# A change to a kernel

A Trainium2 kernel in raw Bass. Each change is traced through the code before it is run; then its result is given, and at the end why.

## The inputs

From the reference program:

~~~python
D_MODEL = 1024
BATCH = 1
SEQ = 256
DEPTH = 2
GRID_W = 64
CTX_LEN = 256
N_MIXERS = 2
N_A = (DEPTH + 1) // 2
N_B = DEPTH // 2
D_MIX = D_MODEL
CHUNK = 128
CM_GROUPS = 8
CM_GROUP_DIM = D_MIX // CM_GROUPS
SSM_GROUP = 16
SSM_GROUPS = D_MIX // SSM_GROUP
SSM_STATE = 64
PEER_HEADS = 8
PEER_KEYS = 128
PEER_EXPERTS = PEER_KEYS * PEER_KEYS
PEER_TOPK = 16
PEER_DKEY = 512
PEER_DHALF = PEER_DKEY // 2
PEER_BLOCK = 128
N_MOD = 6
EPS = 1e-6
CHUNK_2 = 64
QBLOCK = 128
N_A_2 = DEPTH // 2
N_B_2 = DEPTH - N_A_2
FOX_HEADS = 16
FOX_HEAD_DIM = 64
FOX_WIDTH = FOX_HEADS * FOX_HEAD_DIM
MLA_HEADS = 16
MLA_NOPE = 128
MLA_ROPE = 64
MLA_V = 128
KV_LORA = 256
Q_LORA = 768
ROPE_THETA = 10000.0
D_FF = 2816
CONV_W = 3
_drawn_inputs = setup_inputs
def setup_inputs(seed=0):
    out = dict(first_inputs(seed))
    for name, value in second_inputs(seed + 1).items():
        if name != "x":
            out[name + "_2"] = value
    return out
def setup_inputs(seed=0):
    import zlib
    import numpy as np
    out = dict(_drawn_inputs(seed))
    spreads = {}
    factors = {'ctx': 8.0,
     'c_ctx': 8.0,
     'ada_b': 2.832,
     'norm1_g': 7.885,
     'norm2_g': 8.0,
     'final_g': 2.759,
     'cm_ln_g': 8.0,
     'cm_ln_b': 8.0,
     'cm_b_s': 8.0,
     'ssm_lam_re': 8.0,
     'ssm_lam_im': 3.269,
     'ssm_log_step': 4.484,
     'ssm_b_re': 4.671,
     'ssm_b_im': 4.797,
     'ssm_c_re': 4.796,
     'ssm_c_im': 4.724,
     'peer_w_q': 3.276,
     'peer_keys': 3.295,
     'peer_u': 3.658,
     'peer_v': 3.252,
     'fox_norm_2': 8.0,
     'kv_in_norm_2': 8.0,
     'kv_norm_2': 8.0,
     'mla_norm_2': 8.0,
     'q_norm_2': 8.0,
     'ffn_norm_2': 4.926,
     'ffn_conv_b_2': 8.0,
     'final_norm_2': 2.839}
    for name, (base, spread) in spreads.items():
        noise = np.random.default_rng([zlib.crc32(name.encode()), seed]).standard_normal(out[name].shape)
        drawn = base * np.exp(spread * noise) if base else spread * noise
        out[name] = __import__('jax').numpy.asarray(drawn.astype(out[name].dtype))
    for name, factor in factors.items():
        out[name] = (out[name] * factor).astype(out[name].dtype)
    return out
~~~

## The kernel

This version passes the check below. Parts that the changes do not touch are left out, as marked.

~~~python
import math
from contextlib import ExitStack
import numpy as np
import concourse.bass as bass
from concourse import mybir
ALU = mybir.AluOpType
ACT = mybir.ActivationFunctionType
F32 = mybir.dt.float32
U32 = mybir.dt.uint32
F22 = mybir.dt.float32r
HIGH = 0xFFFFF000
AX_X = mybir.AxisListType.X
ds = bass.ds
P = 128
D = 1024
# ... lines 16 to 21 left out
GRID_W = 64
BLK = 2048
COLS = BLK // KT
SLOTS = 4
HEADS, KEYS, TOPK, DHALF = 8, 128, 16, 256
EXPERTS = KEYS * KEYS
RING = 8
GROUPS, GDIM, STATE = 64, 16, 64
# ... lines 30 to 33 left out
FOX_H, FOX_D = 16, 64
MLA_H, NOPE, ROPE, VD = 16, 128, 64, 128
# ... lines 36 to 46 left out
C_ID, C_TRI, C_FOX, C_MLA, C_COS, C_SIN, C_IOTA = 0, 128, 512, 896, 1280, 1536, 1792
# ... lines 48 to 50 left out
    def __init__(self, sem, credit=0):
        self.sem, self.total, self.credit = sem, credit, credit
# ... lines 53 to 58 left out
        self.sem, self.n, self.it, self.per = sem, 0, None, 0
    def link(self, eng, ins):
        self.n += 1
        ins.then_inc(self.sem, 1)
        eng.wait_ge(self.sem, self.n if self.it is None else self.it * self.per + self.n)
# ... lines 64 to 72 left out
def program(nc, t):
    with ExitStack() as ctx:
# ... lines 75 to 88 left out
        CON = sb("CON", [P, C_ALL])
        SM = sb("SM", [P, 512])
        with nc.sbuf_tensor("AR", [P, 30208], F32) as whole_arena:
            AR = whole_arena
# ... lines 93 to 97 left out
        PS = ctx.enter_context(nc.psum_tensor("PS", [P, 8, 512], F32))
# ... lines 99 to 104 left out
        def view(off, *dims):
            n = int(np.prod(dims))
            assert off + n <= 30208
            ap = AR[:, off:off + n]
            if len(dims) == 2:
                return ap.rearrange("p (a b) -> p a b", a=dims[0])
            if len(dims) == 3:
                return ap.rearrange("p (a b c) -> p a b c", a=dims[0], b=dims[1])
            if len(dims) == 4:
                return ap.rearrange("p (a b c d) -> p a b c d", a=dims[0], b=dims[1], c=dims[2])
            return ap
        IDENT = CON[:, C_ID:C_ID + P]
        TRI = CON[:, C_TRI:C_TRI + 3 * P]
        FOX_MASK, MLA_MASK = CON[:, C_FOX:C_FOX + 3 * P], CON[:, C_MLA:C_MLA + 3 * P]
        COS, SIN = CON[:, C_COS:C_COS + SEQ], CON[:, C_SIN:C_SIN + SEQ]
        IOTA = CON[:, C_IOTA:C_IOTA + TOPK]
# ... lines 121 to 142 left out
        def load(slot, n, src, cols=BLK):
            sp.wait_ge(w_used[slot], n + 1)
            sp.dma_start(W[:, slot, 0:cols], src).then_inc(w_full[slot], 16)
# ... lines 146 to 153 left out
        SUMSQ, VAR, STD, RSTD = (SM[:, 4 + 4 * i:8 + 4 * i] for i in range(4))
        def norm(src, tbs, gain=None, mod=None, dst=None, width=D, junk=None, out_ht=True, ht_off=0, grow=None, keep=False):
# ... lines 156 to 193 left out
            def dve_():
# ... lines 195 to 202 left out
                for i, tb in enumerate(tbs):
# ... lines 204 to 206 left out
                    mul = AR[:, mod[i][1]:mod[i][1] + D] if mod else grow
                    one = v.scalar_tensor_tensor(dst(tb), src(tb), RSTD[:, i:i + 1], mul, ALU.mult, ALU.mult)
                    if mod:
                        dve.link(v, one)
                        one = v.tensor_tensor(dst(tb), dst(tb), AR[:, mod[i][0]:mod[i][0] + D], ALU.add)
                    one.then_inc(n_h.sem, 1)
            def pe_():
                if not out_ht:
                    return
                for i, tb in enumerate(tbs):
                    pe.wait_ge(n_h.sem, hh + i + 1)
                    for q in range(halves):
# ... lines 219 to 224 left out
                        for k in range(m):
                            mm = pe.transpose(PS[:, 4 + b % 4, k * P:(k + 1) * P],
                                              dst(tb)[:, (4 * q + k) * P:(4 * q + k + 1) * P], IDENT)
# ... lines 228 to 232 left out
        def turn(src, tbs, kt, ready, ready_at, dst):
# ... lines 234 to 236 left out
            def pe_():
                for i, tb in enumerate(tbs):
                    pe.wait_ge(ready, ready_at(i))
                    for q in range(halves):
                        b = i * halves + q
                        pe.wait_ge(n_ht.sem, ht + max(0, b - 3))
                        for k in range(4):
                            mm = pe.transpose(PS[:, 4 + b % 4, k * P:(k + 1) * P],
                                              src(tb)[:, (4 * q + k) * P:(4 * q + k + 1) * P], IDENT)
# ... lines 246 to 253 left out
        def linear(w, nblk, ntb, lhs, evac, unroll=4, ht_at=None, kt=KT):
# ... lines 255 to 257 left out
            cols = BLK // kt
# ... lines 259 to 262 left out
            def bank(s, tb):
                return PS[:, (s % 2) * 2 + tb // 2, (tb % 2) * cols:(tb % 2 + 1) * cols]
            def pe_():
# ... lines 266 to 268 left out
                with pe.Fori(0, rounds) as r:
                    for s in range(unroll):
                        pe.wait_ge(w_full[s], (r + uw[s] + 1) * 16)
                        pe.wait_ge(sums_taken.sem, r * (unroll * ntb) + (st + (s - 1) * ntb))
                        for tb in range(ntb):
                            for k in range(kt):
                                mm = pe.matmul(bank(s, tb), lhs(k, tb), W[:, s, k * cols:(k + 1) * cols],
# ... lines 276 to 293 left out
        def add_gated(gate_of, ntb, tmp, cols=COLS):
            def evac(blk, tb, sums):
                dst = XA[:, tb, ds(blk * cols, cols)]
                if gate_of is None:
                    return v.tensor_tensor(dst, dst, sums, ALU.add)
                half = tmp[:, tb % 2, :]
                dve.link(v, v.tensor_tensor(half, sums, AR[:, ds(blk * cols + gate_of(tb), cols)], ALU.mult))
# ... lines 301 to 312 left out
        Z = view(FILL, 2, 2 * D)
        GATE1 = view(FILL + 4 * D, D)
        TMPO = view(FILL + 3 * D, 2, 2 * COLS)
        BS = SM[:, 504:512]
# ... lines 317 to 372 left out
        class Norm:
# ... lines 374 to 382 left out
            def load(self, eng):
                first = self.which * 3 * D
                rows_ = mod_scr[self.layer, self.who, first:first + 2 * D]
                eng.dma_start(AR[:, FILL:FILL + 2 * D], row(rows_)).then_inc(self.rows_in.sem, 16)
# ... lines 387 to 425 left out
            def pe(self, which=(0, 1)):
                for b in range(2 * which[0], 2 * which[-1] + 2):
# ... lines 428 to 431 left out
                    for k in range(4):
                        mm = pe.transpose(PS[:, self.banks[b % len(self.banks)], k * P:(k + 1) * P],
                                          H[:, self.tbs[i], (4 * q + k) * P:(4 * q + k + 1) * P], IDENT)
                    mm.then_inc(n_turned.sem, 1)
        sum_done, var_done, v_done, mix_done, mixed, added = (Signal(sem("cm_" + n)) for n in ("sum", "var", "v", "spatial", "mixed", "added"))
        class Mixer:
# ... lines 438 to 498 left out
            def pe_turn(self):
                for j in range(2):
                    for q in range(2):
# ... lines 502 to 505 left out
                        for k in range(4):
                            at = D + (4 * q + k) * P
                            mm = pe.transpose(self.bank(i)[:, k * P:(k + 1) * P], Z[:, j, at:at + P], IDENT)
# ... lines 509 to 583 left out
            def dve_mix(self):
                v.wait_ge(bs_in, 32)
                for j in range(2):
                    for q in range(2):
                        yield from until("dve", self.mix_row + 2 * (2 * j + q) + 3)
                        v.wait_ge(sums_taken.sem, self.tk + 8 + 2 * j + q + 1)
                        for h in range(4):
                            g_ = 4 * q + h
                            u = Z[:, j, D + g_ * P:D + (g_ + 1) * P]
                            one = v.scalar_tensor_tensor(u, Z[:, j, g_ * P:(g_ + 1) * P], BS[:, g_:g_ + 1], u, ALU.add, ALU.mult)
                        one.then_inc(mixed.sem, 1)
                v.sem_inc(w_used[3], 1)
            def dve_out(self, b):
# ... lines 597 to 600 left out
                cols = slice(b * COLS, (b + 1) * COLS)
                gate = GATE1[:, cols].unsqueeze(1).to_broadcast([P, 2, COLS])
                dst = XA[:, self.tbs[0]:self.tbs[0] + 2, cols]
                part = TMPO[:, b % 2, :].rearrange("p (t c) -> p t c", t=2)
                dve.link(v, v.tensor_tensor(part, part, gate, ALU.mult))
# ... lines 606 to 612 left out
        class Matrices:
            def __init__(self):
# ... lines 615 to 638 left out
                assert at[0] <= 2 * RING * D
# ... lines 640 to 680 left out
            def pe(self, c):
                MIN, CST = self.MIN[c % 2], self.CST[c % 2]
                pe.wait_ge(self.min_done, c + 1)
                for half in range(2):
                    if c + half:
                        pe.wait_ge(self.mt_saved, 2 * c + half)
                    for b in range(CG):
                        i, r = (half * CG + b) // 2, b % 2
                        mm = pe.transpose(PS[:, 2 + b // 4, (b % 4) * P:(b % 4 + 1) * P], MIN[:, r, i, :], IDENT)
# ... lines 690 to 698 left out
            def link(ins):
                dve.link(v, ins)
# ... lines 701 to 746 left out
                L(v.tensor_tensor(X1, A_I, LR, ALU.mult))
                L(v.tensor_tensor(X2, K, LI, ALU.mult))
                L(v.tensor_tensor(X1, X1, X2, ALU.subtract))
                L(v.tensor_tensor(self.CO_I, X1, DEN, ALU.mult))
                def over_c(x):
                    return x[:, 0, :].unsqueeze(2).to_broadcast([P, GROUPS, GDIM])
                drain(self.cmul(self.BBR, self.BBI, over_c(self.CO_R), over_c(self.CO_I), self.BR, self.BI, self.T1, self.T2))
            def dve_powers_of(self):
                L, X1, X2, A_R, A_I, PR, PI = self.link, self.X1, self.X2, self.A_R, self.A_I, self.PR, self.PI
                L(v.memset(PR[:, 0], 1.0))
                L(v.memset(PI[:, 0], 0.0))
                L(v.tensor_copy(PR[:, 1], A_R[:, 0]))
                L(v.tensor_copy(PI[:, 1], A_I[:, 0]))
                for n in range(2, T8 + 1):
                    drain(self.cmul(PR[:, n], PI[:, n], PR[:, n - 1], PI[:, n - 1], A_R[:, 0], A_I[:, 0], X1[:, 0], X2[:, 0]))
                for src, i_, o_ in ((PR, self.INR, self.OUTR), (PI, self.INI, self.OUTI)):
                    v.tensor_copy(i_[0:64], src[0:64, T8 - 1::-1, :])
                    v.tensor_copy(o_[0:64], src[0:64, T8:0:-1, :])
                    v.tensor_copy(i_[64:P], src[64:P, 0:T8, :])
                    L(v.tensor_copy(o_[64:P], src[64:P, 1:T8 + 1, :]))
                for r in range(2):
                    L(v.tensor_copy(A8R[:, r, :], PR[:, T8]))
                L(v.tensor_copy(A8S[:, 1, :], PI[:, T8]))
                v.tensor_scalar(A8S[:, 0, :], PI[:, T8], -1.0, None, ALU.mult).then_inc(self.a8_done, 1)
                for x in self.CST:
                    L(v.memset(x, 0.0))
            def dve(self):
                shape = [P, CG, T8, GDIM]
                def by_step(x, c):
                    return x[:, :, c * CG:(c + 1) * CG].rearrange("p s g -> p g s").unsqueeze(3).to_broadcast(shape)
                def by_group(x, c):
                    return x[:, c * CG:(c + 1) * CG, :].unsqueeze(2).to_broadcast(shape)
                def tile(x):
                    return x.rearrange("p g (s c) -> p g s c", s=T8)
                t1, t2 = (x.rearrange("p (g s) c -> p g s c", g=CG) for x in (self.T1, self.T2))
                for c in range(NCH):
                    MIN, CST, MOUT = self.MIN[c % 2], self.CST[c % 2], self.MOUT[c % 2]
                    if c > 1:
                        v.wait_ge(self.k_sums, c - 1)
                    yield from self.cmul(tile(MIN[:, 0]), tile(MIN[:, 1]), by_step(self.INR, c), by_step(self.INI, c),
                                         by_group(self.BBR, c), by_group(self.BBI, c), t1, t2)
                    for d in range(2):
                        half, cols = slice(d * STATE, (d + 1) * STATE), slice(d * GDIM, (d + 1) * GDIM)
                        v.tensor_copy(CST[half, 0, :, cols], self.CR[half, c * CG:(c + 1) * CG, :])
                        last = v.tensor_scalar(CST[half, 1, :, cols], self.CI[half, c * CG:(c + 1) * CG, :], -1.0, None, ALU.mult)
                    last.then_inc(self.min_done, 1)
                    yield
                    if c > 1:
                        v.wait_ge(self.mout_out, (c - 1) * 16)
                    o_r, o_i, c_r, c_i = by_step(self.OUTR, c), by_step(self.OUTI, c), by_group(self.CR, c), by_group(self.CI, c)
                    v.tensor_tensor(t1, o_r, c_r, ALU.mult)
                    yield
                    self.link(v.tensor_tensor(t2, o_i, c_i, ALU.mult))
                    yield
                    self.link(v.tensor_tensor(tile(MOUT[:, 0]), t1, t2, ALU.subtract))
                    yield
                    self.link(v.tensor_tensor(t2, o_i, c_r, ALU.mult))
                    yield
                    self.link(v.tensor_tensor(t1, o_r, c_i, ALU.mult))
                    yield
                    self.link(v.scalar_tensor_tensor(tile(MOUT[:, 1]), t1, -1.0, t2, ALU.mult, ALU.subtract))
                    v.memset(SM[:, 502:503], 0.0).then_inc(self.mout_done, 1)
                    yield
        uv_full = [sem(f"uv_full{s}") for s in range(RING)]
        u_used, v_used = Signal(sem("u_used")), Signal(sem("v_used"), RING)
        key_in = [sem(f"key_in{s}") for s in range(2)]
        q_saved, q_sums = Signal(sem("q_saved"), 2), Signal(sem("q_sums"))
        s_sums, s_saved = Signal(sem("s_sums")), Signal(sem("s_saved"))
        ids_ready, top_shift, exp_done = Signal(sem("ids_ready")), Signal(sem("top_shift")), Signal(sem("exp_done"))
        gelu_done, w_ready, diag_ready = Signal(sem("gelu_done")), Signal(sem("w_ready")), Signal(sem("diag_ready"))
        gate_ready = Signal(sem("gate_ready"))
        y_taken = Signal(sem("y_taken"), 2)
        ring_use = [0]
        key_use = [0]
        no_fill = iter(())
        class Peer:
            UV = view(0, RING, 2 * D)
            KEY = view(16384, 2, 4, KEYS)
            QT = view(17408, 4, 2 * P)
            S = view(18432, 2, 2, KEYS)
# ... lines 827 to 833 stand in the diff
            TS, EX = view(21840, 2, TOPK), view(21872, 2, TOPK)
            NTOP, SUM = view(21904, 2), view(21908, 2)
            TV, IXF, TAB, K12 = (SM[:, 64 + 32 * i:64 + 32 * (i + 1)].rearrange("p (h k) -> p h k", h=2) for i in range(4))
            TI = SM[:, 192:224].bitcast(U32).rearrange("p (h k) -> p h k", h=2)
            TABU = SM[:, 224:256].bitcast(U32).rearrange("p (h k) -> p h k", h=2)
            TC = SM[:, 272:288].bitcast(U32)
            RSUM = SM[:, 306:307]
            ACTV = SM[:, 308:340].rearrange("p (t k) -> p t k", t=2)
            GELU = SM[:, 372:404].rearrange("p (t k) -> p t k", t=2)
            GATE = SM[:, 436:468].rearrange("p (t k) -> p t k", t=2)
            WGT = SM[:, 340:372].rearrange("p (t k) -> p t k", t=2)
            Q_ROWS, SCORE_ROW, LEAD, DIAG_LEAD = 26, 29, 2, 1
            def __init__(self, layer, streams, ht_at):
                self.layer, self.streams, self.ht_at = layer, streams, ht_at
                self.heads = HEADS * len(streams)
                self.units = 2 * self.heads
                self.rows = self.units * TOPK
                self.rb = ring_use[0]
                ring_use[0] += self.rows // RING
                self.kb = key_use[0]
                key_use[0] += self.heads // 2
                self.n_q = [(use(0), use(1)) for _ in range(self.heads)]
                self.uu, self.vu = u_used.plan(self.rows), v_used.plan(self.rows)
                self.qs, self.qm = q_saved.plan(4 * self.heads), q_sums.plan(2 * self.heads)
                self.sm, self.sv = s_sums.plan(self.heads), s_saved.plan(self.heads)
                self.ir, self.tsh, self.ed = ids_ready.plan(self.units), top_shift.plan(self.units), exp_done.plan(self.units)
                self.gd, self.wr, self.dr = gelu_done.plan(self.rows), w_ready.plan(self.rows), diag_ready.plan(self.rows)
                self.gr = gate_ready.plan(self.units)
                self.yt = y_taken.plan(self.units)
            def tb(self, u):
                return self.streams[u // (2 * HEADS)][0][u % 2]
            def first_tb(self, s):
                return self.streams[s // HEADS][0][0]
            def load_key(self, s):
                if s > 1:
                    sp.wait_ge(s_sums.sem, self.sm + s - 1)
                elif self.sm:
                    sp.wait_ge(s_sums.sem, self.sm)
                sp.dma_start(self.KEY[:, s % 2], t["peer_keys"][self.layer, :, s % HEADS].rearrange("p a b k -> p (a b) k")
                             ).then_inc(key_in[s % 2], 16)
            def load_query(self, s, half):
                load(half, self.n_q[s][half], t[f"peer_w_q{self.layer}"][(s % HEADS) * 2 + half])
            def sync(self, fill):
                for s in range(3):
                    self.load_key(s)
                    for half in range(2):
                        self.load_query(s, half)
                for s in range(self.heads):
                    for i in range(2 * TOPK):
                        now["sp"] = s * 2 * TOPK + i
                        next(fill, None)
                        if s + 3 < self.heads:
                            if i == 1:
                                self.load_key(s + 3)
                            if i in (self.Q_ROWS // 2 + 2, self.Q_ROWS + 1):
                                self.load_query(s + 3, int(i > self.Q_ROWS))
                now["sp"] = DONE
                drain(fill)
            def queries(self, s):
                first = self.first_tb(s) * P
                for j in range(4):
                    if j % 2 == 0:
                        pe.wait_ge(w_full[j // 2], (self.n_q[s][j // 2] + 1) * 16)
                    pe.wait_ge(q_saved.sem, self.qs + 4 * s + j - 1)
                    for k in range(KT):
                        mm = pe.matmul(PS[:, j % 2, 0:2 * P], W[:, j // 2, k * COLS + (j % 2) * P:k * COLS + (j % 2 + 1) * P],
                                       HT[:, k, first:first + 2 * P], start=(k == 0), stop=(k == KT - 1))
                        if k == KT - 1:
                            mm.then_inc(w_used[j // 2] if j % 2 else q_sums.sem, 1)
                        yield
            def scores(self, s):
                pe.wait_ge(key_in[s % 2], (self.kb + s // 2 + 1) * 16)
                pe.wait_ge(q_saved.sem, self.qs + 4 * s + 4)
                if self.sv + s:
                    pe.wait_ge(s_saved.sem, self.sv + s)
                for j in range(2):
                    for half in range(2):
                        for c in range(2):
                            mm = pe.matmul(PS[:, 2, (2 * j + half) * KEYS:(2 * j + half + 1) * KEYS],
                                           self.QT[:, half * 2 + c, j * P:(j + 1) * P], self.KEY[:, s % 2, half * 2 + c, :],
                                           start=(c == 0), stop=(c == 1))
                mm.then_inc(s_sums.sem, 1)
            def pe(self, fill, after_first=None):
                pe.wait_ge(sums_taken.sem, self.ht_at[0])
                for s in range(2):
                    drain(self.queries(s))
                    self.scores(s)
                    if after_first and s == 0:
                        after_first()
                left = iter(())
                for r in range(self.rows):
                    u, k = divmod(r, TOPK)
                    s, i = divmod(r, 2 * TOPK)
                    now["pe"] = r
                    if i == 0 and s + 2 < self.heads:
                        if (s + 2) % HEADS == 0:
                            pe.wait_ge(sums_taken.sem, self.ht_at[(s + 2) // HEADS])
                        left, done = self.queries(s + 2), 0
# ... lines 932 to 940 stand in the diff
                            next(left, None)
                            done += 1
                        if i == self.SCORE_ROW:
                            drain(left)
                            self.scores(s + 2)
                    next(fill, None)
                now["pe"] = DONE
                drain(fill)
            def save_query(self, s, j):
                if j % 2:
                    a.wait_ge(w_used[j // 2], self.n_q[s][j // 2] + 2)
                else:
                    a.wait_ge(q_sums.sem, self.qm + 2 * s + j // 2 + 1)
                a.copy(self.QT[:, j, :], PS[:, j % 2, 0:2 * P]).then_inc(q_saved.sem, 1)
            def save_scores(self, s):
                a.wait_ge(s_sums.sem, self.sm + s + 1)
                if self.ir + 2 * s:
                    a.wait_ge(ids_ready.sem, self.ir + 2 * s)
                a.copy(self.S.rearrange("p t h k -> p (t h k)"), PS[:, 2, :]).then_inc(s_saved.sem, 1)
            def exps(self, u):
                j = u % 2
                a.wait_ge(top_shift.sem, self.tsh + u + 1)
                a.activation(self.EX[:, j, :], self.TS[:, j, :], ACT.Exp, bias=self.NTOP[:, j:j + 1],
                             accum_out=self.SUM[:, j:j + 1]).then_inc(exp_done.sem, 1)
            def act(self, fill, after_first=None, tail=iter(())):
                for s in range(2):
                    for j in range(4):
                        self.save_query(s, j)
                        if s and j % 2:
                            self.exps(j // 2)
                    self.save_scores(s)
                    if after_first and s == 0:
                        after_first()
                saves = {-(-self.Q_ROWS * (j + 1) * KT // (4 * KT)) + 2: j for j in range(4)}
                for u in range(self.units):
                    a.wait_ge(gate_ready.sem, self.gr + u + 1)
                    for k in range(TOPK):
                        r = u * TOPK + k
                        s, i = divmod(r, 2 * TOPK)
                        now["act"] = r - self.DIAG_LEAD
                        one = slice(k, k + 1)
                        a.wait_ge(u_used.sem, self.uu + r + 1)
                        a.activation(self.GELU[:, u % 2, one], self.ACTV[:, u % 2, one], ACT.Gelu_apprx_tanh).then_inc(gelu_done.sem, 1)
                        a.wait_ge(gelu_done.sem, self.gd + r + 1)
# ... lines 985 to 991 stand in the diff
                            if i == 2 * TOPK - 1:
                                self.save_scores(s + 2)
                        if k == TOPK - 2 and u + 2 < self.units:
                            self.exps(u + 2)
                        next(fill, None)
                now["act"] = DONE
                drain(fill)
                drain(tail)
            def best16(self, vals, ix, src, scratch):
                m = len(src)
                apart(v)
                for j in range(m):
                    last = v.max(vals[j][:, 0:8], src[j])
                dve.link(v, last)
                yield
                apart(v)
                for j in range(m):
                    v.max_index(ix[j][:, 0:8], vals[j][:, 0:8], src[j])
                    last = v.match_replace(scratch[j], vals[j][:, 0:8], src[j], NEG)
                dve.link(v, last)
                yield
                apart(v)
                for j in range(m):
                    last = v.max(vals[j][:, 8:16], scratch[j])
                dve.link(v, last)
                yield
                apart(v)
                for j in range(m):
                    last = v.max_index(ix[j][:, 8:16], vals[j][:, 8:16], scratch[j])
                dve.link(v, last)
                yield
            def choose(self, u):
                s, j = divmod(u, 2)
                TV, TI, S, S2, TS, TC, TABU, TAB, OH, K12 = (self.TV, self.TI, self.S, self.S2, self.TS, self.TC, self.TABU, self.TAB,
                                                             self.OH, self.K12)
                v.wait_ge(s_saved.sem, self.sv + s + 1)
                yield from self.best16([TV[:, 0, :], TV[:, 1, :]], [TI[:, 0, :], TI[:, 1, :]], [S[:, j, 0, :], S[:, j, 1, :]],
                            [S2[:, 0, :], S2[:, 1, :]])
                v.tensor_copy(self.IXF, TI)
                dve.link(v, v.tensor_tensor(self.CAND.rearrange("p (a b) -> p a b", a=TOPK),
                                            TV[:, 0, :].unsqueeze(2).to_broadcast([P, TOPK, TOPK]),
                                            TV[:, 1, :].unsqueeze(1).to_broadcast([P, TOPK, TOPK]), ALU.add))
                yield
                yield from self.best16([TS[:, j, :]], [TC], [self.CAND], [self.CAND2])
                v.tensor_scalar(self.NTOP[:, j:j + 1], TS[:, j, 0:1], -1.0, None, ALU.mult).then_inc(top_shift.sem, 1)
                v.tensor_scalar(TABU[:, 0, :], TC, 4, None, ALU.logical_shift_right)
                dve.link(v, v.tensor_scalar(TABU[:, 1, :], TC, 15, None, ALU.bitwise_and))
                dve.link(v, v.tensor_copy(TAB, TABU))
                yield
                flat = OH.rearrange("p h k j -> p (h k) j")
                dve.link(v, v.tensor_tensor(flat, TAB.rearrange("p h k -> p (h k)").unsqueeze(2).to_broadcast([P, 2 * TOPK, TOPK]),
                                            IOTA.unsqueeze(1).to_broadcast([P, 2 * TOPK, TOPK]), ALU.is_equal))
                yield
                dve.link(v, v.tensor_tensor(OH, OH, self.IXF.unsqueeze(2).to_broadcast([P, 2, TOPK, TOPK]), ALU.mult))
                yield
                dve.link(v, v.tensor_reduce(K12.rearrange("p h k -> p (h k)"), flat, AX_X, ALU.add))
                dve.link(v, v.scalar_tensor_tensor(self.EX2, K12[:, 0, :], float(KEYS), K12[:, 1, :], ALU.mult, ALU.add))
                v.tensor_scalar(self.IDS[:, u % 4, :], self.EX2, float(self.layer * EXPERTS), None, ALU.add).then_inc(ids_ready.sem, 1)
            def gates(self, u):
                j = u % 2
                v.wait_ge(exp_done.sem, self.ed + u + 1)
                dve.link(v, v.reciprocal(self.RSUM, self.SUM[:, j:j + 1]))
                if u >= 2:
                    v.wait_ge(w_ready.sem, self.wr + (u - 1) * TOPK)
                v.tensor_scalar(self.GATE[:, j, :], self.EX[:, j, :], self.RSUM, None, ALU.mult).then_inc(gate_ready.sem, 1)
            def add_rows(self, u):
                tb = self.tb(u)
                gate = self.streams[u // (2 * HEADS)][1]
                if u % (2 * HEADS) == 0:
# ... lines 1061 to 1068 stand in the diff
                    v.memset(SM[:, 500:501], 0.0).then_inc(x_ready.sem, 1)
# ... lines 1070 to 1075 stand in the diff
                        v.wait_ge(n_h.sem, self.streams[u // (2 * HEADS)][2])
                    ahead = self.choose(u + 2) if u + 2 < self.units else iter(())
                    for k in range(TOPK):
                        r = u * TOPK + k
                        now["dve"] = r - self.LEAD
                        v.wait_ge(uv_full[r % RING], (self.rb + r // RING + 1) * 16)
                        rows_ = self.UV[:, r % RING, 0:D]
                        v.tensor_tensor_reduce(rows_, rows_, H[:, self.tb(u), :], 1.0, 0.0,
                                               ALU.mult, ALU.add, self.ACTV[:, u % 2, k:k + 1]).then_inc(u_used.sem, 1)
                        next(fill, None)
                        next(ahead, None)
                        if k == 6 and u + 1 < self.units:
                            self.gates(u + 1)
                        if k == 9 and u:
                            self.add_rows(u - 1)
                    drain(ahead)
                now["dve"] = DONE
                drain(fill)
                drain(tail)
                self.add_rows(self.units - 1)
            def pool(self):
                for r in range(self.rows):
                    u, k = divmod(r, TOPK)
                    if k == 0:
                        g.wait_ge(ids_ready.sem, self.ir + u + 1)
                        apart(g)
                    g.wait_ge(v_used.sem, self.vu + r + 1 - RING)
                    apart(g)
                    g.indirect_dma_start(out=self.UV[:, r % RING, :], out_offset=None, in_=t["peer_uv"],
                                         in_offset=bass.IndirectOffsetOnAxis(ap=self.IDS[:, u % 4, k:k + 1], axis=0)).then_inc(uv_full[r % RING], 16)
        XB = SEQ // T8
        u_out = [Signal(sem("ssm_u_out0")), Signal(sem("ssm_u_out1"))]
        slm_in, uc_in = [Signal(sem("ssm_slm_in0")), Signal(sem("ssm_slm_in1"))], [Signal(sem("ssm_uc_in0")), Signal(sem("ssm_uc_in1"))]
        uc_cut, ut_sums, ut_saved, v_sums, vf_saved, vb_saved = (Signal(sem("ssm_" + n)) for n in
            ("uc_cut", "ut_sums", "ut_saved", "v_sums", "vf_saved", "vb_saved"))
        step_in = Signal(sem("ssm_step_in"))
        scanned = sem("ssm_ctx_scanned")
        in_saved = sem("ssm_in_saved")
        class States:
            W_RATE, CHUNK = 1.5, 14
            def __init__(self, tbs, banks, turn_banks, state_banks, slm, uc, ucg, ut, v_at, ht_at, row0=0):
                self.tbs, self.banks, self.turn_banks, self.state_banks = tbs, banks, turn_banks, state_banks
                self.slm, self.uc, self.ucg, self.ut, self.v_at, self.ht_at, self.row0 = slm, uc, ucg, ut, v_at, ht_at, row0
                self.who = 1 if tbs == CTX_TB else 0
                self.shared = banks == turn_banks == state_banks
                self.slots = (2, 3, 2, 3) if tbs == CTX_TB else (0, 1, 2, 3)
                self.n_in = [use(s) for s in self.slots]
                self.tk = sums_taken.plan(4) if tbs == CTX_TB else None
                self.in_taken = (sums_taken.sem, self.tk + 4) if tbs == CTX_TB else (in_saved, 4)
                self.uo = u_out[self.who].plan(32)
                self.sl = [slm_in[x].plan(16 * (NCH // len(slm))) if x < len(slm) else None for x in range(2)]
                self.ui = [uc_in[x].plan(16 * (NCH // len(uc))) if x < len(uc) else None for x in range(2)]
                self.cut, self.us, self.ud, self.vs, self.vf, self.vb = (x.plan(NCH) for x in
                                                                        (uc_cut, ut_sums, ut_saved, v_sums, vf_saved, vb_saved))
                self.chunk_row = row0 + 4 * 2 * KT / self.W_RATE + 8
                self.end = self.chunk_row + NCH * self.CHUNK + 4
            def load_in(self, b):
                load(self.slots[b], self.n_in[b], t["ssm_w_in"][b])
            def store_inputs(self):
                sp.wait_ge(sums_taken.sem, self.tk + 4)
                for j, tb in enumerate(self.tbs):
                    at = (0 if self.who else SEQ) + j * P
                    sp.dma_start(u_scr[at:at + P, :], H[:, tb, :]).then_inc(u_out[self.who].sem, 16)
                sp.wait_ge(u_out[self.who].sem, self.uo + 32)
            def load_chunk(self, c):
                ns, nu = len(self.slm), len(self.uc)
                rows_ = u_scr[0 if self.who else SEQ:(0 if self.who else SEQ) + SEQ].rearrange("(k s) d -> k s d", s=T8)
                if c >= nu:
                    sp.wait_ge(uc_cut.sem, self.cut + c - nu + 1)
                    sp.wait_ge(ut_sums.sem, self.us + c - nu + 1)
                sp.dma_start(self.uc[c % nu], rows_[:, :, c * P:(c + 1) * P]).then_inc(uc_in[c % nu].sem, 16)
                if c >= ns:
                    sp.wait_ge(v_sums.sem, self.vs + c - ns + 1)
                sp.dma_start(self.slm[c % ns].rearrange("p g r x -> p (g r x)"), min_scr[c]).then_inc(slm_in[c % ns].sem, 16)
            def sync(self):
                for b in range(4):
                    yield from until("sp", self.row0 + (b - 1) * 2 * KT / self.W_RATE)
                    self.load_in(b)
                yield from until("sp", self.chunk_row - 7)
                self.store_inputs()
# ... lines 1156 to 1171 left out
            def pe_turn(self, c):
# ... lines 1173 to 1183 left out
                for i in range(CG):
                    mm = pe.transpose(PS[:, self.turn_banks[c % nt], i * XB:(i + 1) * XB], ucg[:, i, :], IDENT[0:XB, 0:XB])
# ... lines 1186 to 1288 left out
        class LagZero:
# ... lines 1290 to 1306 left out
            def dve(self):
                yield from until("dve", self.row0 + 4)
                v.wait_ge(lag_in, 48)
                eye = IDENT[0:GDIM, 0:GDIM].unsqueeze(1).to_broadcast([GDIM, GROUPS, GDIM])
# ... lines 1311 to 1322 left out
        YC = [view(at, T8, P)[0:XB] for at in (10368, 11392)]
# ... lines 1324 to 1370 left out
        class XStates(States):
# ... lines 1372 to 1390 left out
            def pe_turn_sums(self, c):
# ... lines 1392 to 1395 left out
                for r in range(2):
                    for i in range(2):
                        at = (2 * r + i) * P
                        mm = pe.transpose(PS[:, self.state_banks[c % 2], at:at + P], STATES_T[c % 2][:, i, r * P:(r + 1) * P], IDENT)
# ... lines 1400 to 1410 left out
            def load_chunk(self, c):
# ... lines 1412 to 1414 left out
                rows_ = u_scr[SEQ:2 * SEQ].rearrange("(k s) d -> k s d", s=T8)
                sp.dma_start(self.uc[c % n], rows_[:, :, c * P:(c + 1) * P]).then_inc(uc_in[c % n].sem, 16)
# ... lines 1417 to 1435 left out
        class Outputs:
# ... lines 1437 to 1458 left out
            def dve_scan(self, h, between=None):
                gr = slice(h * HALF, (h + 1) * HALF)
# ... lines 1461 to 1500 left out
            def act_save(self, c):
# ... lines 1502 to 1504 left out
                for i in range(4):
                    one = a.copy(YC[c % 2].rearrange("k t (h i x) -> k i h t x", h=2, i=4)[:, i, :, ::-1, :],
                                 PS[32 * i:32 * i + XB, 2 + c % 2, 0:2 * P].rearrange("k (h t x) -> k h t x", h=2, t=T8))
                one.then_inc(y_saved, 1)
            def pe_turn(self, c):
# ... lines 1510 to 1512 left out
                for s in range(T8):
                    mm = pe.transpose(PS[:, 4 + c % 2, s * XB:(s + 1) * XB], YC[c % 2][:, s, :], IDENT[0:XB, 0:XB])
# ... lines 1515 to 1521 left out
            def sums(self, n, tb):
                return PS[:, self.bank(n, tb), tb * COLS:(tb + 1) * COLS]
            def pe_project(self):
                pe.wait_ge(sums_taken.sem, self.st + NCH)
                last = [(n, tb) for tb in range(2) for n in range(self.NW - 2, self.NW)]
                for n, tb in [(n, tb) for n in range(self.NW - 2) for tb in range(2)] + last:
# ... lines 1528 to 1531 left out
                    for k in range(KT):
                        mm = pe.matmul(self.sums(n, tb), HT[:, k, tb * P:(tb + 1) * P],
# ... lines 1534 to 1538 left out
            def act_project(self):
# ... lines 1540 to 1545 left out
                for tb in range(2):
# ... lines 1547 to 1550 left out
                    a.activation(SG[:, tb, :], self.sums(n, tb), ACT.Sigmoid).then_inc(sg_done, 1)
            def dve_gated(self, n, tb):
                cols = slice(n // 2 * COLS, (n // 2 + 1) * COLS)
                dst, x = XA[:, tb, cols], TMP[:, tb, :]
                dve.link(v, v.tensor_tensor(x, self.sums(n - 1, tb), SG[:, tb, :], ALU.mult))
                dve.link(v, v.tensor_tensor(x, x, G1X[:, cols], ALU.mult))
# ... lines 1557 to 1590 left out
        HALF_ROWS = 2 * HEADS * TOPK
# ... lines 1592 to 1716 left out
        def first_sync():
            for one, n in [(one, 1) for one in w_used] + primed_sems:
                sp.sem_inc(one, n)
# ... lines 1720 to 1724 left out
            for one in ada0:
                one.load_bias(sp)
# ... lines 1727 to 1995 left out
        att_sums, neg_ready, pv_sums = (sem("att_" + n) for n in ("sums", "negmax", "pv_sums"))
        s_taken, att_exp, pt_sums, pt_saved, o_taken = (primed("att_" + n) for n in ("s_taken", "exp", "turned", "pt_saved", "o_taken"))
        def fox(ht_at):
            O = view(0, 2, D)
            VT = view(2048, 2, D)
            QP, KP = view(4096, 2, SEQ), view(4608, 2, SEQ)
            LT = view(5120, 2, SCORES)
# ... lines 2003 to 2007 left out
            ZF, AF, LF = view(8336, 2, FOX_H), view(8368, 2, FOX_H), view(8400, 2, FOX_H)
# ... lines 2009 to 2034 left out
            def pe_():
# ... lines 2036 to 2052 left out
                def scores(r, s):
# ... lines 2054 to 2057 left out
                    heads = [slice(i * FOX_D, (i + 1) * FOX_D) for i in range(2)]
# ... lines 2059 to 2068 left out
                def values(r, s):
                    j = r * 2 + s
                    for i in range(2):
                        pe.wait_ge(att_exp, 1 + j * 4 + (2 * i + 2))
                        pe.wait_ge(pt_saved, 1 + j * 2)
                        for k in range(3):
                            mm = pe.transpose(PS[:, 5 + i, k * P:(k + 1) * P], PB[:, i, k * P:(k + 1) * P], IDENT)
# ... lines 2076 to 2146 left out
            def dve_():
                def gates(j):
                    v.wait_ge(att_sums, j)
                    for i in range(2):
                        for lo, hi, tb in ((0, SEQ, 0), (SEQ, SCORES, 1)):
                            one = v.tensor_tensor(LT[:, i, lo:hi], TRI[:, lo:hi], LF[:, tb, ds(j * 2 + i, 1)].to_broadcast([P, hi - lo]), ALU.mult)
                        one.then_inc(lt_ready, 1)
# ... lines 2154 to 2177 left out
                sums = PS[:, 7, 0:2 * FOX_H].rearrange("p (t h) -> p t h", t=2)
                dve.link(v, v.tensor_tensor(ZF, sums, BF.unsqueeze(1).to_broadcast([P, 2, FOX_H]), ALU.add))
# ... lines 2180 to 2203 left out
        def split_rows(ht_at, tmp, halves=2):
            for tb in range(2):
                for q in range(halves):
                    v.wait_ge(n_ht.sem, ht_at - 2 * halves + tb * halves + q + 1)
                    k4, cols = slice(4 * q, 4 * q + 4), slice(tb * P, (tb + 1) * P)
                    last = split([XP[:, x, k4, cols] for x in range(2)], HT[:, k4, cols], tmp[:, k4, cols])
# ... lines 2210 to 2375 left out
        def mla_down(ht_at):
# ... lines 2377 to 2400 left out
            def act_():
                for b in range(n_blk):
                    s = b % SLOTS
                    a.wait_ge(w_used[s], uw[s] + b // SLOTS + 2)
                    sums = PS[:, b, :].rearrange("p (t c) -> p t c", t=2)
                    dst = H[:, 0:2, b * COLS:(b + 1) * COLS] if b < n_blk - 2 else H[:, 2:4, 0:KVL] if b == n_blk - 2 else RAW
                    a.copy(dst, sums).then_inc(saved, 1)
# ... lines 2408 to 2412 left out
        def mla(ht_at):
# ... lines 2414 to 2417 left out
            VT = view(4096, 2, HV)
            QN, KN = view(8192, G4, SEQ), view(9216, G4, SEQ)
# ... lines 2420 to 2431 left out
            out_sync, out_pe, out_take, out_end = linear(t["mla_out"], 8, 2, lambda k, tb: OT[:, k, tb * P:(tb + 1) * P],
                                                         add_gated(None, 2, None, cols=P), ht_at=turn_end, kt=HV // P)
            mark = mark_x()
            n_h_at = n_h.total
            def sync():
                with sp.Fori(0, ROUNDS) as r:
                    for s in range(3):
                        load(s, r + uw[s], wblock(t["mla_uq"], r * 3 + s), cols=QK * COLS)
                    load(3, r + uw[3], wblock(t["mla_ukv"], r))
                out_sync()
            def pe_():
# ... lines 2443 to 2468 left out
                def scores(r):
# ... lines 2470 to 2472 left out
                    for (lo, hi), q in zip(PIECES, (slice(0, P), slice(P, SEQ))):
                        keys = slice(0, hi - lo)
                        for i in range(G4):
                            pe.matmul(PS[:, i, lo:hi], QN[:, i, q], KN[:, i, keys], start=True, stop=False)
                        for x in range(2):
                            for i in range(G4):
                                b = slice(i * 32, (i + 1) * 32)
# ... lines 2480 to 2482 left out
                def values(r):
                    for i in range(G4):
                        pe.wait_ge(att_exp, BY_ROWS + 1 + r * (2 * G4) + (2 * i + 2))
                        for k in range(3):
                            mm = pe.transpose(PS[:, i, k * P:(k + 1) * P], PB[:, i, k * P:(k + 1) * P], IDENT)
# ... lines 2488 to 2505 left out
            def act_():
                def save(r):
                    for u in range(UNITS):
# ... lines 2509 to 2514 left out
                        sums = PS[:, 4 + u % 4, :]
                        two = sums.rearrange("p (m t) -> p m t", m=2)
                        if u < 2:
                            one = a.activation(QN[:, 2 * u:2 * u + 2, :], two, ACT.Copy, scale=scale)
                        elif u == 2:
                            a.wait_ge(roped, r)
                            one = a.activation(RAW, two, ACT.Copy, scale=scale)
                        elif u < 5:
                            one = a.copy(KN[:, 2 * (u - 3):2 * (u - 3) + 2, :], two)
                        else:
                            one = a.copy(VT[:, u - 5, ds(r * (G4 * VD), G4 * VD)], sums)
                        one.then_inc(p_taken, 1)
# ... lines 2527 to 2653 left out
def constants():
    rows = np.repeat(np.arange(SEQ // GRID_W, dtype=np.float32), GRID_W)
    cols = np.tile(np.arange(GRID_W, dtype=np.float32), SEQ // GRID_W)
    pos = np.concatenate([sincos(rows, D // 2), sincos(cols, D // 2)], axis=-1).astype(np.float32)
# ... lines 2658 to 2672 left out
    c[:, C_IOTA:C_IOTA + TOPK] = np.arange(TOPK)
# ... lines 2674 to 2702 left out
    half = ROPE // 2
# ... lines 2704 to 2732 left out
~~~

## The check

Each version is built for the chip and then run in the instruction-level simulator with its race detector on. The run must end, and the outputs must be finite and agree with the reference within bounds. A version can fail by a data race, a semaphore race, a deadlock, NaN or inf, wrong values, a read of memory that it has not written, or a refusal by the build. The simulator fills memory that was never written with NaN and refuses most reads of bytes that still belong to an earlier tile. The race detector takes semaphore waits and drains, with what follows from them, as order. Queue order serves between TensorE's matmuls and transposes, except in the row-tile case below; on another engine it does not order a compute instruction's write after an earlier compute instruction's read, whatever the distance. It also counts as data races, when nothing orders them, two engines on one PSUM bank and 32-partition quadrant, reads included; two matmuls from different row tiles of one tiling mode into one bank and quadrant; and two Pool instructions in which different Q7 cores both read or both write the same 16 partitions, the cores being counted from each operand's start partition. A wait on an engine's compute instruction covers its earlier compute instructions. Most reads of SBUF or PSUM bytes last written under another tensor's name are refused, padding included.

## Change 1, to the kernel above

~~~diff
--- before.py
+++ after.py
@@ -827,7 +827,8 @@
             S2 = view(18944, 2, KEYS)
             CAND, CAND2 = view(19200, 2 * KEYS), view(19456, 2 * KEYS)
             OH = view(19712, 2, TOPK, TOPK)
-            DIAG = view(20224, 4, P)
+            HP = P // 2
+            DIAG, EYES = view(20224, 4, HP), view(20480, HP)
             YG = view(20736, D)
             IDS = view(21760, 4, TOPK).bitcast(U32)
             EX2 = view(21824, TOPK)
@@ -932,9 +933,11 @@
                     if k == 0:
                         pe.wait_ge(y_taken.sem, self.yt + u - 1)
                     pe.wait_ge(diag_ready.sem, self.dr + r + 1)
-                    for c in range(2):
-                        mm = pe.matmul(PS[:, 4 + (u % 2) * 2 + c, :], self.DIAG[:, r % 4, :], self.UV[:, r % RING, D + c * 512:D + (c + 1) * 512],
-                                       start=(k == 0), stop=(k == TOPK - 1))
+                    for x in range(2):
+                        for i in range(2):
+                            c, rows_ = (i + x) % 2, slice(i * self.HP, (i + 1) * self.HP)
+                            mm = pe.matmul(PS[c * self.HP:(c + 1) * self.HP, 4 + (u % 2) * 2 + i, :], self.DIAG[rows_, r % 4, :],
+                                           self.UV[rows_, r % RING, D + c * 512:D + (c + 1) * 512], start=(k == 0), stop=(k == TOPK - 1))
                     mm.then_inc(v_used.sem, 1)
                     if s + 2 < self.heads:
                         while done < min(4 * KT, (i + 1) * 4 * KT / self.Q_ROWS):
@@ -985,7 +988,7 @@
                         a.mul(self.WGT[:, u % 2, one], self.GELU[:, u % 2, one], self.GATE[:, u % 2, one]).then_inc(w_ready.sem, 1)
                         a.wait_ge(w_ready.sem, self.wr + r + 1)
                         a.wait_ge(v_used.sem, self.vu + r - 3)
-                        a.mul(self.DIAG[:, r % 4, :], IDENT, self.WGT[:, u % 2, k:k + 1]).then_inc(diag_ready.sem, 1)
+                        a.mul(self.DIAG[:, r % 4, :], self.EYES, self.WGT[:, u % 2, k:k + 1]).then_inc(diag_ready.sem, 1)
                         if s + 2 < self.heads:
                             if i in saves:
                                 self.save_query(s + 2, saves[i])
@@ -1061,8 +1064,11 @@
                     v.wait_ge(*self.streams[u // (2 * HEADS)][3])
                 v.wait_ge(v_used.sem, self.vu + (u + 1) * TOPK)
                 v.wait_ge(y_taken.sem, self.yt + u)
-                sums = PS[:, 4 + (u % 2) * 2:6 + (u % 2) * 2, :].rearrange("p a b -> p (a b)")
-                dve.link(v, v.tensor_tensor(self.YG, sums, gate, ALU.mult))
+                for i in range(2):
+                    for c in range(2):
+                        out, here, cols = slice(i * self.HP, (i + 1) * self.HP), slice(c * self.HP, (c + 1) * self.HP), slice(c * 512, (c + 1) * 512)
+                        one = v.tensor_tensor(self.YG[out, cols], PS[here, 4 + (u % 2) * 2 + i, :], gate[here, cols], ALU.mult)
+                dve.link(v, one)
                 v.tensor_tensor(XA[:, tb, :], XA[:, tb, :], self.YG, ALU.add).then_inc(y_taken.sem, 1)
                 if u % (2 * HEADS) >= 2 * HEADS - 2:
                     v.wait_ge(y_taken.sem, self.yt + u + 1)
@@ -1070,6 +1076,9 @@
             def dve(self, fill, tail=iter(())):
                 for u in range(2):
                     drain(self.choose(u))
+                for i in range(2):
+                    half = slice(i * self.HP, (i + 1) * self.HP)
+                    dve.link(v, v.tensor_copy(self.EYES[half], IDENT[half, half]))
                 self.gates(0)
                 for u in range(self.units):
                     if u % (2 * HEADS) == 0:
~~~

### Trace

1. Hunks in order.
   - Views: `DIAG` shrinks to 4×64 words at 20224, and `EYES` (64 words) is new at 20480.
   - PE row body: one matmul pair becomes four 64×64-tile matmuls in nested `for x` and `for i` loops, into banks 4 to 7. `v_used` is incremented once.
   - ACT: the diagonal is built from `EYES` instead of `IDENT`.
   - `add_rows`: four 64-partition products replace one. There is one link, and banks 4 + (u%2)*2 + i are read.
   - `dve`: two linked copies fill `EYES` before `gates(0)`.

2. Space. `DIAG` covers 20224 + 4·64 = 20480 and `EYES` ends at 20544. `YG` starts at 20736. The old `DIAG` ran to 20736, so all of this lies in its old bytes. `HP` is used directly in class-body calls, which is legal Python. No overlap among the printed Peer views.

3. Is `EYES` written before ACT reads it? DVE does `v.tensor_copy(self.EYES[half], IDENT[half, half])` for partitions 0..63 and 64..127, each linked, and only then `self.gates(0)`. ACT waits `gate_ready.sem, self.gr + u + 1` before its first row, so the copies are covered. `IDENT[64:128, 64:128]` is again an identity. The DVE read of `IDENT` follows `s_saved`, which follows PE work. The CON load is left out, but `choose` already reads `IOTA` from the same tensor. Written in time.

4. What does the diagonal hold? Partition p has w_p at column p%64. For i=0, `DIAG[0:64]` is diag(w_0..w_63). For i=1, `DIAG[64:128]` is diag(w_64..w_127). The right operand has the same rows, so both operands start at 0 or both at 64, which are legal row tiles.

5. Do two row tiles meet in a bank? With u=0:
   - x=0,i=0: c=0, bank 4, partitions 0..63.
   - x=0,i=1: c=1, bank 5, partitions 64..127.
   - x=1,i=0: c=1, bank 4, partitions 64..127.
   - x=1,i=1: c=0, bank 5, partitions 0..63.

   Bank 4 sees only row tile 0 and bank 5 only row tile 64. The Trainium skill's PSUM page says a first matmul clears bits over the bank times the quadrants written. These four regions are disjoint, so `start=(k == 0)` damages no neighbour. Sound.

6. Does one increment on the last matmul suffice? The TensorE page of the Trainium skill says matmuls complete in program order, which makes a single increment on the last tile sound. The check also says a wait on an engine's compute instruction covers its earlier compute instructions. Enough.

7. Evacuation. Bank +i, partition half c holds tokens of half i and columns of half c. `self.YG[out, cols]` with `out` from i, and `PS[here, ...]` and `gate[here, cols]` from c, matches that. The gate is used for every token of a stream, so it should be one row on all partitions; its load is left out. Inputs are one PSUM and one SBUF operand at the same start, so there is no pair of SBUF inputs in different quadrants. The four outputs are disjoint, and the link on the last covers them before the `XA` addition. Correct.

8. Do the new loop variables touch names used later in the same function? `pe` begins each row with `s, i = divmod(r, 2 * TOPK)`. The old inner loop bound only `c`. The new one is `for i in range(2):`, in the same function scope. After it, `i` is 1 for every row. Two later lines read `i`: `while done < min(4 * KT, (i + 1) * 4 * KT / self.Q_ROWS)` and `if i == self.SCORE_ROW:`. The test `if i == 0 and s + 2 < self.heads` runs before the loop and still sees the true value.

9. Run it with heads at least 8 and KT = 8 (D/P, so COLS = 256).
   - r=0: `left = self.queries(2)`, `done = 0`. After the matmuls i=1, so the bound is 2·32/26 = 2.46 and the `while` steps three times. That issues three of the eight matmuls of j=0. The `q_sums` increment sits at k=7 and is not reached.
   - r=1: the bound is again 2.46 and done=3, so nothing is issued.
   - r=15: same.
   - r=29: the true i would be 29, but i is 1. `if i == self.SCORE_ROW` is false, so neither `drain(left)` nor `self.scores(2)` is emitted.
   - r=32: `left` is replaced by `queries(3)`, and the rest of head 2 is lost. This repeats for every later head.

   Only heads 0 and 1, drained in the prologue, ever get full queries and scores.

10. Who waits on the lost increments? ACT: `saves` has its first key at ceil(6.5)+2 = 9 for j=0. At r=9, `self.save_query(2, 0)` waits `q_sums.sem` ≥ qm + 2·2 + 0 + 1 = qm+5. Heads 0 and 1 gave four increments (two each, for even j). The fifth would come from head 2, j=0, k=7, which does not exist. Later-head matmuls at j=0 also stop after three, so nothing else supplies it. ACT stops at r=9, after `diag_ready` for row 9.

11. Consequences. PE at r=10 waits `diag_ready.sem, self.dr + 11` and stops. `v_used` stays at ten rows, so Pool stops once its ring of 8 runs ahead, and DVE then starves on `uv_full`. DVE's `choose(4)` would also wait for `s_saved` of head 2, which is never raised. Independently, SP's loads for head 3 wait for `w_used` from head 2. No other printed increment frees any of these.

12. Does another fault come first? Before r=9 the new accesses are ordered (steps 3, 5, 6, 7). The three partial matmuls of head 2 write bank 0 behind the usual `q_saved` wait, and nothing reads that bank before the stall. No race precedes it.

13. Weighing. The tiling, the banks, the arithmetic and `EYES` all hold. The shadowed `i` in `pe` is certain on every schedule: the query and score work for heads 2 and up is not issued, and ACT waits for a fifth `q_sums` increment that no instruction makes. The forecast is a deadlock in the first Peer phase.

Verdict before the run: it deadlocks (chance of passing: 2 in 100).

### Result

The version deadlocked.

~~~text
DeadlockException: Deadlock detected!
simulate(): machine quiescent with 45 timeline(s) still parked — deadlock:
  core 0 I-11201: parked on SemWait { wait: SyncWait { sync_type: semaphore, id: 147, ant_name: Some("q_sums"), wait_mode: sem_ge_imm, wait_value: Some(5), wait_reg: None }, receive_overhead_ns: 8 }
  core 0 I-18594: parked on SemWait { wait: SyncWait { sync_type: semaphore, id: 136, ant_name: Some("uv_full2"), wait_mode: sem_ge_imm, wait_value: Some(48), wait_reg: None }, receive_overhead_ns: 7 }
  core 0 I-185: parked on SemWait { wait: SyncWait { sync_type: semaphore, id: 104, ant_name: Some("w_used0"), wait_mode: sem_ge_imm, wait_value: Some(14), wait_reg: None }, receive_overhead_ns: 0 }
  core 0 I-2419: parked on SemWait { wait: SyncWait { sync_type: semaphore, id: 155, ant_name: Some("diag_ready"), wait_mode: sem_ge_imm, wait_value: Some(11), wait_reg: None }, receive_overhead_ns: 29 }
[cut]
~~~

## Trying a fix

Steps 8 to 10 found it: the inner `i` hides the row's. I-11201, parked on `q_sums` at 5, is `save_query(2, 0)`; I-2419, on `diag_ready` at 11, is row 10. Renaming the new inner variable restores both later tests.

~~~diff
--- before.py
+++ after.py
@@ -935,7 +935,7 @@
                     pe.wait_ge(diag_ready.sem, self.dr + r + 1)
                     for x in range(2):
-                        for i in range(2):
-                            c, rows_ = (i + x) % 2, slice(i * self.HP, (i + 1) * self.HP)
-                            mm = pe.matmul(PS[c * self.HP:(c + 1) * self.HP, 4 + (u % 2) * 2 + i, :], self.DIAG[rows_, r % 4, :],
+                        for y in range(2):
+                            c, rows_ = (y + x) % 2, slice(y * self.HP, (y + 1) * self.HP)
+                            mm = pe.matmul(PS[c * self.HP:(c + 1) * self.HP, 4 + (u % 2) * 2 + y, :], self.DIAG[rows_, r % 4, :],
                                            self.UV[rows_, r % RING, D + c * 512:D + (c + 1) * 512], start=(k == 0), stop=(k == TOPK - 1))
                     mm.then_inc(v_used.sem, 1)
~~~

With `y` inside, `i` keeps its value from `divmod`, so all 32 query matmuls and `self.scores(s + 2)` are issued again. Operands, banks and increments stay the same. The stall came at row 9, so `add_rows` and its half-shifted products had not run yet; a fault there, or an earlier left-out user of the `EYES` bytes, could still show. The printed order supports both, so a pass is likely. Chance of passing: 85 in 100.

The patched version passed the check.

The pass confirms that restoring the row's `i` ends the stall, and that `EYES`, the 64-row tiles and the four products in `add_rows` pass the check together; the patched version was not run on a chip. The patch cures the fault, adds no wait and gives up no part of the change. The name `y` is safe, since no line of `pe` outside these loops reads or binds it. The forecast's doubt about earlier users of the `EYES` bytes rested on left-out lines.

## Why change 1 failed

The rule comes from Python: a loop variable outlives its loop, so an inner loop that reuses a name can change what later lines of that function emit, where they read the name before it is bound again. Before the change the inner loop bound only `c`, which no later printed line of the row body reads. A chip would hang too (not run), because the emitted program lacks the increments; the hang page of the Trainium skill names unsatisfiable semaphore waits as a cause.

The trace in hindsight. Step 8 decided it, by listing the later readers of `i`; steps 9 and 10 gave counts that hold when recounted. Step 7 left the gate's load to unprinted lines, and step 3 did so for the CON load. The patched version keeps the 64-row tiles, `EYES` and the four products of `add_rows`, so its pass settles those doubts for the simulator only. The trace named no second independent fault, and the run showed none.

To carry over. When a change adds a loop to an instruction-emitting Python function, check each new loop variable against names the same function reads afterwards, and count the increments that the altered branches still emit.
